# A change to a kernel

A Trainium2 kernel in Tile. Each change is traced through the code before it is run; then its result is given, and at the end why.

## The inputs

From the reference program:

~~~python
D_MODEL = 2048
BATCH = 1
SEQ = 256
DEPTH = 1
CHUNK = 64
SWA_Q_HEADS = 16
SWA_KV_HEADS = 4
SWA_HEAD_DIM = 64
SWA_GROUP = SWA_Q_HEADS // SWA_KV_HEADS
WINDOW = 128
WINDOW_CHUNKS = WINDOW // CHUNK
BAND = (WINDOW_CHUNKS + 1) * CHUNK
SWA_Q_W = SWA_Q_HEADS * SWA_HEAD_DIM
SWA_KV_W = SWA_KV_HEADS * SWA_HEAD_DIM
GDN_HEADS = 8
GDN_HEAD_DIM = 128
GDN_W = GDN_HEADS * GDN_HEAD_DIM
CONV_WIDTH = 4
IN_SIZES = (SWA_Q_W, SWA_KV_W, SWA_KV_W, GDN_W, GDN_W, GDN_W, GDN_W,
            GDN_HEADS, GDN_HEADS, D_MODEL, D_MODEL)
IN_WIDTH = sum(IN_SIZES)
N_GROUPS = 4
EXPERTS_PER_GROUP = 8
N_EXPERTS = N_GROUPS * EXPERTS_PER_GROUP
TOP_K = 2
EXPERT_FF = 512
DEEPNORM_ALPHA = (2 * DEPTH) ** 0.25
DEEPNORM_BETA = (8 * DEPTH) ** -0.25
LN_EPS = 1e-5
RMS_EPS = 1e-6
NEG_INF = -1e30
kernel_name = 'hybrid_swa_gdn_hier_moe_deepnorm_adaln'
_first_inputs = setup_inputs
_narrow_inputs = setup_inputs
~~~

The reference program's inputs, by name, type and shape:

~~~text
x: float32 [1, 256, 2048]
c: float32 [1, 2048]
w_ada: float32 [1, 2048, 12288]
b_ada: float32 [1, 12288]
w_in: float32 [1, 2048, 9744]
conv_w: float32 [1, 4, 3072]
swa_sinks: float32 [1, 16]
gdn_a_log: float32 [1, 8]
gdn_dt_bias: float32 [1, 8]
gdn_norm_w: float32 [1, 128]
w_proj_a: float32 [1, 1024, 2048]
w_proj_b: float32 [1, 1024, 2048]
w_out: float32 [1, 2048, 2048]
ln1_g: float32 [1, 2048]
ln1_b: float32 [1, 2048]
w_router_group: float32 [1, 2048, 4]
b_router_group: float32 [1, 4]
w_router_expert: float32 [1, 2048, 32]
b_router_expert: float32 [1, 32]
w_gate_up: float32 [1, 32, 2048, 1024]
w_down: float32 [1, 32, 512, 2048]
ln2_g: float32 [1, 2048]
ln2_b: float32 [1, 2048]
~~~

## The kernel

This version passes the check below. Parts that the changes do not touch are left out, as marked.

~~~python
import math
from contextlib import ExitStack
import concourse.bass as bass
import concourse.tile as tile
from concourse import mybir
from concourse.bass import ds
from concourse._compat import with_exitstack
F32 = mybir.dt.float32
F32R = mybir.dt.float32r
AF = mybir.ActivationFunctionType
ALU = mybir.AluOpType
AX = mybir.AxisListType
PSUM = bass.MemoryType.PSUM
P = 128
D = 2048
KT = D // P
S = 256
NT = S // P
CH = 64
HQ = 16
GH = 8
HG = 4
# ... lines 23 to 51 left out
_S, SW = _cols((("conv", 96), ("sink", 16), ("alog", 8), ("dt", 8), ("nw", 1), ("wba", 16 * 32)))
_R, RW = _cols((("br", 36), ("wr", 16 * 64)))
@with_exitstack
def tile_block(ctx: ExitStack, tc: tile.TileContext, A: dict, out: bass.AP, dbg=None, upto=99):
    nc = tc.nc
    V, SC, G, T = nc.vector, nc.scalar, nc.gpsimd, nc.tensor
    MUL, ADD, SUB = ALU.mult, ALU.add, ALU.subtract
# ... lines 59 to 73 left out
    gd = up.enter_context(tc.tile_pool(name="gd", bufs=1, side="right"))
# ... lines 75 to 84 left out
    def SM(n):
        o, w = _S[n]
        return sml[:, o:o + w]
    ident, ones = C("ident"), C("ones")
    epsl = cp.tile([P, 1], F32, name="epsl")
    epsr = cp.tile([P, 1], F32, name="epsr")
    G.memset(epsl, LN_EPS)
    G.memset(epsr, RMS_EPS)
    def ln_stats(src, nm):
        st = cp.tile([P, 4, 6], F32, tag="st", name=f"st{nm}", bufs=2)
        for j in range(4):
            V.bn_stats(st[:, j, :], src[:, j * 512:(j + 1) * 512])
        mv = cp.tile([P, 2], F32, tag="mv", name=f"mv{nm}", bufs=4)
        V.bn_aggr(mv, st)
        rs = cp.tile([P, 1], F32, tag="rs", name=f"rs{nm}", bufs=4)
# ... lines 100 to 102 left out
    def ln_affine(dst, src, mu, rs, g, b, cols):
        V.scalar_tensor_tensor(dst[:, cols], src[:, cols], mu, g[:, cols], op0=SUB, op1=MUL)
        V.scalar_tensor_tensor(dst[:, cols], dst[:, cols], rs, b[:, cols], op0=MUL, op1=ADD)
    csil = rb.tile([P, KT], F32, name="csil")
    SC.activation(csil, craw[:, 0:KT], AF.Silu)
    crep = gd.tile([P, KT, 32], F32, name="crep")
    V.tensor_copy(crep, csil.unsqueeze(2).to_broadcast([P, KT, 32]))
# ... lines 110 to 113 left out
    ps_w = pps.enter_context(tc.tile_pool(name="ps_w", bufs=2, space=PSUM))
    ps_a = pps.enter_context(tc.tile_pool(name="ps_a", bufs=1, space=PSUM))
    ps_g = pps.enter_context(tc.tile_pool(name="ps_g", bufs=5, space=PSUM))
    r2 = up.enter_context(tc.tile_pool(name="r2", bufs=1, side=R))
    cmx = gd.tile([P, MW], F32, name="cmx")
    sml = gd.tile([P, SW], F32, name="sml")
    def pg(nm):
        return ps_g.tile([P, 512], F32, tag="g", name=nm)
    def spread(p, src, q):
        n = src.shape[0]
        T.matmul(p, ident[:n, q:q + 1].to_broadcast([n, p.shape[0]]), src, start=True, stop=True)
# ... lines 125 to 130 left out
    def first_mods():
        def use(i, q, mr):
            dst = (sh1c, sc1c)[i][:, 4 * q:4 * q + 4]
            p = pg(f"fc{i}{q}")
            for m in range(4):
                T.transpose(p[:, m * P:(m + 1) * P], mr[:, m * P:(m + 1) * P], ident)
            V.tensor_reduce(dst, p.rearrange("p (m j r) -> p m j r", m=4, j=4)[:, :, :, 0], axis=AX.X, op=ADD)
            V.scalar_tensor_tensor(dst, dst, float(i), craw[:, KT * (i + 1) + 4 * q:KT * (i + 1) + 4 * q + 4],
                                   op0=ADD, op1=ADD)
            if i == 0:
                for k in range(4 * q, 4 * q + 4):
                    V.tensor_scalar(xT[:, k, :], xT[:, k, :], sc1c[:, k:k + 1], sh1c[:, k:k + 1], op0=MUL, op1=ADD)
                    SC.copy(uh[:, k, :], xT[:, k, :])
                    V.tensor_tensor(ul[:, k, :], xT[:, k, :], uh[:, k, :].bitcast(F32), op=SUB)
        late = []
        room = early_room()
        for q in range(4):
            for i in (1, 0):
                pa = pg(f"fa{i}{q}")
                for t in range(4):
                    src = A["w_a01"][(4 * i + q) * 4 + t]
                    if room:
                        w = room.pop(0)
                        nc.sync.dma_start(w, src)
                    else:
                        w = wload(src)
# ... lines 157 to 161 left out
                    if t < 3:
                        yield
                mr = rb.tile([P, 512], F32, tag="mr", name=f"fr{i}{q}")
                SC.copy(mr, pa)
# ... lines 166 to 169 left out
                yield
        if late:
            use(*late.pop())
        yield
    mrs = {}
    def ada_steps(which):
        for i in which:
            acc = r1.tile([P, D], F32, tag="acc", name=f"acc{i}")
            G.memset(acc, 0.0)
            nc.scalar.dma_start(acc[0:1, :], A["b24"][4 * i:4 * i + 4, :].rearrange("(o a) b -> o (a b)", o=1))
            for k in range(KT if i < 5 else KT - LATE):
                w = ada_tile(i, k)
                for hf in range(2):
                    hc = slice(hf * 1024, (hf + 1) * 1024)
                    V.scalar_tensor_tensor(acc[:, hc], w[:, hc], csil[:, k:k + 1], acc[:, hc], op0=MUL, op1=ADD)
                    yield
# ... lines 186 to 190 left out
            for k in late:
                yield
# ... lines 193 to 197 left out
            SC.copy(mr, pa)
# ... lines 199 to 201 left out
            yield
    ada = ada_steps((2, 3, 4, 5))
    def mod_cols(mr, dst, add1):
        p = pg("mc")
        for m in range(4):
            T.transpose(p[:, m * P:(m + 1) * P], mr[:, m * P:(m + 1) * P], ident)
        src = p.rearrange("p (m j r) -> p j m r", m=4, j=4)[:, :, :, 0]
        V.tensor_scalar(dst.rearrange("p (j m) -> p j m", j=4), src, 1.0, float(add1), op0=MUL, op1=ADD)
    uh = r2.tile([P, KT, S], F32R, name="uh")
    ul = r2.tile([P, KT, S], F32R, name="ul")
    sh1c = gd.tile([P, KT], F32, name="sh1c")
    sc1c = gd.tile([P, KT], F32, name="sc1c")
# ... lines 214 to 220 left out
    for t in range(NT):
        x0 = xx[:, t, :]
        mu, rs = ln_stats(x0, f"a{t}")
        V.tensor_scalar(x0, x0, mu, rs, op0=SUB, op1=MUL)
        for kq in range(4):
            p = pg(f"xt{t}{kq}")
            for k in range(4):
                T.transpose(p[:, k * P:(k + 1) * P], x0[:, (4 * kq + k) * P:(4 * kq + k + 1) * P], ident)
            SC.copy(xT[:, 4 * kq:4 * kq + 4, t * P:(t + 1) * P], p.rearrange("p (k s) -> p k s", k=4))
    def split(w, n=1024):
        h = r1.tile([P, n], F32R, tag="wh", name="wh", bufs=3)
        lo = r1.tile([P, n], F32R, tag="wl", name="wl", bufs=2)
        SC.copy(h, w)
        V.tensor_tensor(lo, w, h.bitcast(F32), op=SUB)
        return h, lo
    def mm3(p, a, b, first, last):
        T.matmul(p, a[0], b[0], start=first, stop=False)
        T.matmul(p, a[0], b[1], start=False, stop=False)
        T.matmul(p, a[1], b[0], start=False, stop=last)
    jobs, held = [], {}
    def pieces(todo):
        for m, use in todo:
# ... lines 243 to 247 left out
            def fin(sp, hf, m=m, st=st, use=use):
# ... lines 249 to 252 left out
                for k in range(8):
                    kk = slice(k * P, (k + 1) * P)
                    K = 8 * hf + k
                    mm3(p[:, :S], (h[:, kk], lo[:, kk]), (uh[:, K, :], ul[:, K, :]), K == 0, K == KT - 1)
                    if k % 2 and k < 7:
                        yield
# ... lines 259 to 262 left out
    def quarter(q, dsts):
        for t in range(len(dsts) // 4):
# ... lines 265 to 269 left out
            def fin(sp, hf, t=t):
                h, lo = sp
                p = ps_w.tile([P, 512], F32, tag="ws", name=f"wq{q}{t}{hf}")
                for m in range(2):
                    for k in range(4):
                        kk = slice(k * 256 + m * P, k * 256 + m * P + P)
                        mm3(p[:, m * S:(m + 1) * S], (h[:, kk], lo[:, kk]), (uh[:, 4 * q + k, :], ul[:, 4 * q + k, :]),
                            k == 0, k == 3)
                        if k % 2 and m + k < 4:
                            yield
                dst = dsts[4 * t + 2 * hf].rearrange("p m s -> p (m s)")
                if q == 0:
                    SC.copy(dst, p)
                else:
                    V.tensor_tensor(dst, dst, p, op=ADD)
# ... lines 285 to 289 left out
    def run(chain=None, per=1.0, adas=0.0, steps=None, drain=True, split_at=None):
# ... lines 291 to 293 left out
        for i, (_, fin) in enumerate(todo):
# ... lines 295 to 297 left out
                c += per / 4
                while chain is not None and c >= 1.0:
                    c -= next(chain, None) or 1.0
                a += adas / 4
                while a >= 1.0:
                    next(steps if steps is not None else ada, None)
                    a -= 1.0
                next(sub, None)
            for _ in sub:
                pass
        del jobs[:len(todo)]
        if drain and chain is not None:
            for _ in chain:
                pass
# ... lines 312 to 321 stand in the diff
        baT = gd.tile([P, S], F32, name="baT")
        wba = SM("wba").rearrange("p (k c) -> p k c", k=KT)
        pb = pg("ba")
        for k in range(KT):
            j = 32 * (k % 4)
            T.matmul(pb[j:j + 32, :S], wba[:, k, :], xT[:, k, :], start=(k < 4), stop=(k >= KT - 4))
        V.tensor_copy(baT, pb[:, :S])
        yield
        sel = M("sel")
        p = pg("bat")
        for t in range(NT):
            T.matmul(p[:, 16 * t:16 * t + 16], baT[:, t * P:(t + 1) * P], sel, start=True, stop=True)
        pv = p[:, :32].rearrange("p (t c) -> p t c", t=NT)
        SC.activation(beta, pv[:, :, 0:8], AF.Sigmoid)
        V.tensor_tensor(gg, pv[:, :, 8:16], SM("dt").unsqueeze(1).to_broadcast([P, NT, GH]), op=ADD)
        yield
        e1 = gd.tile([P, NT, GH], F32, name="e1")
        d1 = gd.tile([P, NT, GH], F32, name="d1")
        l1 = gd.tile([P, NT, GH], F32, name="l1")
        zz = gd.tile([P, NT, GH], F32, name="zz")
        ea = gd.tile([P, GH], F32, name="ea")
        V.tensor_scalar(e1, gg, -1.0, None, op0=MUL)
        V.tensor_tensor(e1, e1, gg, op=ALU.min)
        SC.activation(e1, e1, AF.Exp)
        SC.activation(ea, SM("alog"), AF.Exp)
        V.tensor_scalar(l1, e1, 1.0, None, op0=ADD)
        V.tensor_scalar(d1, l1, -1.0, None, op0=ADD)
        SC.activation(l1, l1, AF.Ln)
        V.tensor_scalar(zz, d1, 0.0, None, op0=ALU.is_equal)
        V.tensor_add(d1, d1, zz)
        V.reciprocal(d1, d1)
        V.tensor_tensor(l1, l1, d1, op=MUL)
        V.tensor_add(l1, l1, zz)
        V.tensor_tensor(l1, l1, e1, op=MUL)
        V.tensor_scalar(gg, gg, 0.0, None, op0=ALU.max)
# ... lines 357 to 359 left out
        yield
        for t in range(NT):
            p = pg(f"cu{t}")
            T.matmul(p[:, :GH], M("cum"), gg[:, t, :], start=True, stop=True)
            V.tensor_copy(cum[:, t, :], p[:, :GH])
        yield
        for t in range(NT):
            p = pg(f"cl{t}")
            T.matmul(p[:, 0:GH], M("sell"), cum[:, t, :], start=True, stop=True)
            for c in range(2):
                T.matmul(p[:, GH * (c + 1):GH * (c + 2)], M("selc")[:, c * P:(c + 1) * P], cum[:, t, :],
                         start=True, stop=True)
            V.tensor_tensor(kdw[:, t, :], p[:, 0:GH], cum[:, t, :], op=SUB)
            SC.activation(dec[:, 2 * t:2 * t + 2, :], p[:, GH:3 * GH].rearrange("p (c h) -> p c h", c=2), AF.Exp)
# ... lines 374 to 402 stand in the diff
        def ub(ap):
            return ap.unsqueeze(1).to_broadcast([P, U, 64])
# ... lines 405 to 442 stand in the diff
        for c in range(2):
            T.matmul(pr[64 * c:64 * c + 64, :], ones[64 * c:64 * c + 64, 0:64], dg[64 * c:64 * c + 64],
                     start=True, stop=True)
        yield
        V.tensor_tensor(u3(dg), u3(pr), cgu, op=SUB)
        V.tensor_scalar(dg, dg, 0.0, None, op0=ALU.min)
        SC.activation(dg, dg, AF.Exp)
        G.tensor_tensor(u3(decb), u3(dg), ub(M("incl")), op=MUL)
        G.tensor_tensor(u3(decb), u3(decb), wju, op=MUL)
# ... lines 452 to 465 stand in the diff
        V.tensor_tensor(BT, pk, decb, op=MUL)
        yield
        lev = M("lev").rearrange("p (l i) -> p l i", l=6)
        def each(dst, L, Rr, t):
            for h in range(HG):
                u = t * HG + h
                for c in range(2):
                    r = slice(64 * c, 64 * c + 64)
                    T.matmul(dst[r, 64 * h:64 * h + 64], u3(L)[r, u, :], Rr(u)[r, :], start=True, stop=True)
        def half(ap, t):
            return ap[:, 256 * t:256 * t + 256]
        def hb(ap):
            return ap.unsqueeze(1).to_broadcast([P, HG, 64])
        def h3(ap):
            return ap.rearrange("p (u i) -> p u i", u=HG)
        for l in range(6):
            for t in range(NT):
                py = pg(f"py{gi}{l}{t}")[:, :256]
                each(py, BT, (lambda u: M("id64")) if l == 0 else (lambda u: u3(Tm)[:, u, :]), t)
                V.tensor_tensor(h3(half(Y, t)), h3(py), hb(lev[:, l, :]), op=MUL)
                yield
            for t in range(NT):
                prr = pg(f"prr{gi}{l}{t}")[:, :256]
                each(prr, Y, (lambda u: M("id64")) if l == 0 else (lambda u: u3(Rm)[:, u, :]), t)
                if l == 0:
                    G.tensor_tensor(h3(half(Tm, t)), hb(M("id64")), h3(half(Y, t)), op=SUB)
                    V.tensor_tensor(h3(half(Rm, t)), hb(M("id64")), h3(prr), op=SUB)
                else:
                    if l < 5:
                        pt = pg(f"ptt{gi}{l}{t}")[:, :256]
                        each(pt, Rm, lambda u: u3(Y)[:, u, :], t)
                        V.tensor_tensor(half(Tm, t), half(Tm, t), pt, op=SUB)
# ... lines 498 to 552 stand in the diff
        SC.activation(ssq, ssq, AF.Sqrt, bias=epsr, scale=1.0 / 128)
# ... lines 554 to 560 stand in the diff
    def attn_v():
        for g in range(2):
            p = pg(f"vt{g}")
            for t in range(NT):
                T.transpose(p[:, t * P:(t + 1) * P], a0[:, 10 + g, t * P:(t + 1) * P], ident)
            V.tensor_copy(at["v"][:, :, g * P:(g + 1) * P], p[:, :S].rearrange("p (t c) -> p t c", t=NT))
            yield
    def attn_score(u):
        g, hp = u // 2, u % 2
        s0 = pg(f"s0{u}")
        s1 = [pg(f"s1{u}{b}") for b in range(2)]
        for hh in range(2):
            q = at["q"][:, 4 * g + 2 * hp + hh, :P]
            T.matmul(s0[:, hh * P:(hh + 1) * P], q, at["k0"][:, 0, g, :], start=True, stop=True)
# ... lines 575 to 582 left out
        mx = r2.tile([P, NT, 4], F32, tag="mx", name=f"mx{u}", bufs=2)
        V.tensor_reduce(mx[0:64, 0, :], s0[0:64, :, 0:64], axis=AX.X, op=ALU.max)
        V.tensor_reduce(mx[64:128, 0, :], s0[64:128, :, :], axis=AX.X, op=ALU.max)
        for b in range(2):
            V.tensor_reduce(mx[0:64, 1, 2 * b:2 * b + 2], s1[b][0:64, :, 0:192], axis=AX.X, op=ALU.max)
            V.tensor_reduce(mx[64:128, 1, 2 * b:2 * b + 2], s1[b][64:128, :, 64:256], axis=AX.X, op=ALU.max)
        sk = SM("sink")[:, 4 * u:4 * u + 4]
        nm = r2.tile([P, NT, 4], F32, tag="nm", name=f"nm{u}", bufs=2)
        es = r2.tile([P, NT, 4], F32, tag="es", name=f"es{u}", bufs=2)
        for t in range(NT):
            V.scalar_tensor_tensor(nm[:, t, :], mx[:, t, :], 64 ** -0.5, sk, op0=MUL, op1=ALU.max)
            V.tensor_tensor(es[:, t, :], sk, nm[:, t, :], op=SUB)
        V.tensor_scalar(nm, nm, -1.0, None, op0=MUL)
        Pt = at["P"][:, u % 3, :].rearrange("p (h k) -> p h k", h=4)
        G.memset(Pt[0:64, :, 64:128], 0.0)
        G.memset(Pt[0:64, :, 320:384], 0.0)
        G.memset(Pt[64:128, :, 128:192], 0.0)
        at[u] = Pt
        return s0, s1, nm, es
    def attn_exp(u, s0, s1, nm, es):
        Pt = at[u]
        sm_ = r2.tile([P, NT, 4], F32, tag="sm", name=f"sm{u}", bufs=2)
        SC.activation(es, es, AF.Exp)
        for i in range(4):
            b, hb_ = i // 2, i % 2
            for r0, t, src, k0, k1 in ((0, 0, s0[:, i, :], 0, 64), (64, 0, s0[:, i, :], 0, 128),
                                       (0, 1, s1[b][:, hb_, :], 0, 192), (64, 1, s1[b][:, hb_, :], 64, 256)):
                SC.activation(Pt[r0:r0 + 64, i, t * P + k0:t * P + k1], src[r0:r0 + 64, k0:k1], AF.Exp,
                              bias=nm[r0:r0 + 64, t, i:i + 1], scale=64 ** -0.5,
                              accum_out=sm_[r0:r0 + 64, t, i:i + 1])
            yield
        V.tensor_add(sm_, sm_, es)
        V.reciprocal(sm_, sm_)
        for h in range(4):
            SC.activation(Pt[:, h, P:3 * P], Pt[:, h, P:3 * P], AF.Copy, scale=sm_[:, 1, h:h + 1])
        V.tensor_tensor(Pt[:, :, 0:P], Pt[:, :, 0:P], sm_[:, 0, :].unsqueeze(2).to_broadcast([P, 4, P]), op=MUL)
        yield
    def attn_out(u, hh):
        g, hp = u // 2, u % 2
        h = 2 * hp + hh
        pa, pb = pg(f"pa{u}{hh}"), pg(f"pb{u}{hh}")
        dst = [pa[:, j * P:(j + 1) * P] for j in range(4)] + [pb[:, j * P:(j + 1) * P] for j in range(2)]
        for j in range(6):
            T.transpose(dst[j], at[u][:, 2 * (j // 3) + hh, (j % 3) * P:(j % 3 + 1) * P], ident)
        PT = r2.tile([P, 768], F32, tag="PT", name=f"PT{u}{hh}")
        SC.copy(PT[:, :512], pa)
        SC.copy(PT[:, 512:], pb[:, :256])
        yield
# ... lines 631 to 636 left out
        hilo(oh[0][:, 4 * g + h, :], ol[0][:, 4 * g + h, :], o)
        yield
    def attn():
        at["P"] = r1.tile([P, 3, 1536], F32, tag="G1", name="attP")
        k0 = at["k0"] = r2.tile([P, 2, 2, P], F32, name="k0")
        for half in range(2):
            lo = 64 * half
            G.memset(k0[64 - lo:128 - lo, half], 0.0)
            SC.copy(k0[lo:lo + 64, half], at["k"][lo:lo + 64, :, :P])
        oo = r1.tile([P, 2, 8, S], F32R, tag="M0", name="oA")
        oh[0], ol[0] = oo[:, 0], oo[:, 1]
        for u in range(5):
            if u < 4:
                sc = attn_score(u)
                yield
            if u:
                yield from attn_out(u - 1, 0)
            if u < 4:
                yield from attn_exp(u, *sc)
            if u:
                yield from attn_out(u - 1, 1)
    def seq(*gens):
        for x in gens:
            yield from x
    def few(it, n):
        for _ in range(n):
            next(it, None)
            yield
    a0 = r2.tile([P, KT, S], F32, tag="X1", name="a0")
    at["q"], at["k"], at["v"] = a0[:, 0:8, :], a0[:, 8:10, :], a0[:, 12:14, :]
    szT = gd.tile([P, 8, S], F32, name="szT")
    def z_silu():
        SC.activation(szT, szT, AF.Silu)
        yield
    dsts = [a0[:, i:i + 2, :] for i in range(11)] + [None] + [szT[:, i:i + 2, :] for i in range(7)] + [None]
# ... lines 672 to 679 left out
    for dst, n in ((sml, "small"), (cmx, "cmx")):
        V.tensor_copy(dst[:, 0:1], sh1c[:, 0:1])
        nc.sync.dma_start(dst, A[n])
# ... lines 683 to 691 left out
    def proj_todo(ab, use):
        late = []
        for m in range(KT):
            st = {}
            def sig(ps, m=m, st=st):
                st["g"] = gd.tile([P, S], F32, tag="gt", name=f"gt{ab}_{m}", bufs=3)
                SC.activation(st["g"], ps, AF.Sigmoid)
# ... lines 699 to 702 left out
            def fin(sp, m=m, st=st):
                h, lo = sp
                p = ps_w.tile([P, 512], F32, tag="ws", name=f"pp{ab}{m}")
                for k in range(8):
                    kk = slice(k * P, (k + 1) * P)
                    mm3(p[:, :S], (h[:, kk], lo[:, kk]), (oh[ab][:, k, :], ol[ab][:, k, :]), k == 0, k == 7)
                    if k % 2 and k < 7:
                        yield
                use(m, p[:, :S], st["g"])
            pieces([(44 + 16 * ab + m, sig)])
            late.append((prep, fin))
            if m:
                jobs.append(late.pop(0))
        jobs.append(late.pop(0))
    def use_a(m, p, gt):
        V.tensor_tensor(mga[:, m, :], p, gt, op=MUL)
    def use_b(m, p, gt):
        V.tensor_tensor(gt, p, gt, op=MUL)
        V.tensor_tensor(gt, mga[:, m, :], gt, op=ADD)
        hilo(mh[:, m, :], ml[:, m, :], gt)
    proj_todo(0, use_a)
    run(gdn(1), PER[2], ADA[2])
# ... lines 725 to 737 stand in the diff
    run(out_b(), PER[3], ADA[3])
    up.close()
    mo = ctx.enter_context(tc.tile_pool(name="mo", bufs=1, reuse_waits="tile"))
    x = [mo.tile([P, D], F32, name=f"x{t}") for t in range(NT)]
    for t in range(NT):
        nc.sync.dma_start(x[t], A["x"][t * P:(t + 1) * P, :])
    wm1 = ctx.enter_context(tc.tile_pool(name="wm1", bufs=NW1, reuse_waits="tile"))
    rwx = ExitStack()
    rw = rwx.enter_context(tc.tile_pool(name="rw", bufs=1, side=R, reuse_waits="tile"))
    ahead = []
    def load_ahead():
        n = len(ahead)
        w = wm1.tile([P, 2048], F32, tag="w1", name="w1")
        nc.sync.dma_start(w, A["w_gu"][n])
        ahead.append(w)
    def out_todo():
        for c in range(4):
            ps = []
            for q in range(4):
# ... lines 757 to 763 left out
                def fin(sp, hf, c=c, q=q, ps=ps):
                    h, lo = sp
                    if q == 0 and hf == 0:
                        ps += [pg(f"mx{c}{t}") for t in range(NT)]
                    for k2 in range(2):
                        k = 4 * q + 2 * hf + k2
                        kk = slice(k2 * 512, (k2 + 1) * 512)
                        for t in range(NT):
                            ts_ = slice(t * P, (t + 1) * P)
                            mm3(ps[t], (mh[:, k, ts_], ml[:, k, ts_]), (h[:, kk], lo[:, kk]), k == 0, k == KT - 1)
                            if 2 * k2 + t < 3:
                                yield
                    if q == 3 and hf == 1:
                        evac(c, ps)
# ... lines 778 to 790 left out
    gc = [rw.tile([P, 512], F32, tag="gc", name=f"gc{c}", bufs=2) for c in range(4)]
    l1 = []
    def g1_row(c):
        p = ps_w.tile([P, 512], F32, tag="ws", name=f"g1{c}")
        spread(p, mrs[2], 32 * c)
        SC.copy(gc[c], p)
    wr = RI("wr").rearrange("p (k c) -> p k c", k=KT)
    def router_prep():
# ... lines 799 to 804 left out
        V.tensor_tensor(wr, wr, sc2c.unsqueeze(2).to_broadcast([P, KT, 64]), op=MUL)
        G.memset(wr[:, :, 36:37], 1.0)
        V.tensor_add(wsel, ident[:, 0:37], ident[:, 64:101])
# ... lines 808 to 810 left out
        for j in range(2):
            T.matmul(pb[:, 64 * j:64 * j + 36], rc[:, j:j + 1].to_broadcast([36, P]), ident[:36, :36],
                     start=True, stop=True)
        V.tensor_tensor(br, pb[:, :36], RI("br"), op=ADD)
        V.tensor_scalar(ncs, pb[:, 64:100], -1.0, None, op0=MUL)
    def g2_rows(cs):
        for c in cs:
            p = ps_w.tile([P, 512], F32, tag="ws", name=f"g2{c}")
            spread(p, mrs[5], 32 * c)
            SC.copy(g2b[:, c * 512:(c + 1) * 512], p)
    def evac(c, ps):
        cs = slice(c * 512, (c + 1) * 512)
        for t in range(NT):
            mt = rw.tile([P, 512], F32, tag="mt", name=f"mt{c}{t}", bufs=2)
            V.tensor_tensor(mt, ps[t], gc[c], op=MUL)
            V.scalar_tensor_tensor(x[t][:, cs], x[t][:, cs], ALPHA, mt, op0=MUL, op1=ADD)
            V.bn_stats(sb[:, t, c, :], x[t][:, cs])
# ... lines 828 to 854 left out
    V.tensor_reduce(nb1, l1[1], axis=AX.X, op=ADD)
# ... lines 856 to 858 left out
    def logits(c):
        for k in range(4):
            K = 4 * c + k
            j = 64 * (k % 2)
            T.matmul(pl[j:j + 64, :S], wr[:, K, :], uqs[c][:, k, :], start=(K < 2), stop=(K >= KT - 2))
    for c in range(4):
        cs = slice(c * 512, (c + 1) * 512)
        uq = rw.tile([P, 4, S], F32, tag="uq", name=f"uq{c}", bufs=2)
        for t in range(NT):
            V.scalar_tensor_tensor(x[t][:, cs], x[t][:, cs], mv[:, t, 0:1], l1[0][:, cs], op0=SUB, op1=MUL)
            V.scalar_tensor_tensor(x[t][:, cs], x[t][:, cs], rs[:, t], l1[1][:, cs], op0=MUL, op1=ADD)
            p = pg(f"ut{t}{c}")
            for k in range(4):
                T.transpose(p[:, k * P:(k + 1) * P], x[t][:, (4 * c + k) * P:(4 * c + k + 1) * P], ident)
            SC.copy(uq[:, :, t * P:(t + 1) * P], p.rearrange("p (k s) -> p k s", k=4))
            scr = rw.tile([P, 512], F32, tag="mt", name=f"sq{c}{t}", bufs=2)
            SC.activation(scr, x[t][:, cs], AF.Square, bias=nb1, accum_out=s2[:, t, c:c + 1])
# ... lines 876 to 880 left out
    SC.copy(lt, pl[:, :S])
# ... lines 882 to 887 left out
    V.tensor_reduce(sv[:, :, 0], s2, axis=AX.X, op=ADD)
    py = pl[:, 0:128].rearrange("p (t c) -> p t c", t=NT)[:, :, 36:37]
    V.tensor_scalar(dv, py, 1.0 / D, nb1, op0=MUL, op1=ADD)
    V.tensor_scalar(mv, py, 1.0 / D, None, op0=MUL)
    V.tensor_tensor(dv, dv, dv, op=MUL)
    V.scalar_tensor_tensor(sv, sv, 1.0 / D, dv, op0=MUL, op1=SUB)
    SC.activation(rs, sv, AF.Sqrt, bias=epsl)
    V.reciprocal(rs, rs)
    for t in range(NT):
        V.scalar_tensor_tensor(L[:, t, :], ncs, mv[:, t, 0:1], pl[:, 64 * t:64 * t + 36], op0=MUL, op1=ADD)
        V.scalar_tensor_tensor(L[:, t, :], L[:, t, :], rs[:, t], br, op0=MUL, op1=ADD)
# ... lines 899 to 904 left out
    mo = ctx.enter_context(tc.tile_pool(name="moe", bufs=1, reuse_waits="tile"))
    xh = [mo.tile([P, D], F32, name=f"xh{t}") for t in range(NT)]
    for t in range(NT):
        SC.activation(xh[t], x[t], AF.Identity, bias=nmr[:, t], scale=rs2[:, t])
        g2_rows((2 * t, 2 * t + 1))
    pps.close()
    ps_gu = ctx.enter_context(tc.tile_pool(name="ps_gu", bufs=2, space=PSUM, reuse_waits="tile"))
    ps_d = ctx.enter_context(tc.tile_pool(name="ps_d", bufs=2, space=PSUM, reuse_waits="tile"))
    ps_m = ctx.enter_context(tc.tile_pool(name="ps_m", bufs=2, space=PSUM, reuse_waits="tile"))
# ... lines 914 to 917 left out
    def b3(ap, n):
        return ap.to_broadcast([P, NT, n])
# ... lines 920 to 925 left out
    def tied_max(mxv, q, src, dn, i):
        for t in range(NT):
            V.tensor_reduce(mxv[:, t, :], src[:, t, :], axis=AX.X, op=ALU.max)
        for t in range(NT):
            V.scalar_tensor_tensor(q[:, t, :], src[:, t, :], mxv[:, t, :], C(dn), op0=ALU.is_equal, op1=MUL)
        for t in range(NT):
            V.tensor_reduce(qm[:, i, t:t + 1], q[:, t, :], axis=AX.X, op=ALU.max)
        for t in range(NT):
            V.tensor_scalar(q[:, t, :], q[:, t, :], qm[:, i, t:t + 1], None, op0=ALU.is_equal)
    def over_groups(dst, src):
        for t in range(NT):
            V.tensor_tensor(dst[:, t, :].rearrange("p (g e) -> p g e", g=NGRP),
                            src[:, t, :].unsqueeze(1).to_broadcast([P, NGRP, 8]),
                            og[:, t, :].unsqueeze(2).to_broadcast([P, NGRP, 8]), op=MUL)
    tied_max(mg, og, gl, "d4", 0)
    for t in range(NT):
        V.tensor_tensor(tg[:, t, :].rearrange("p (g e) -> p g e", g=NGRP),
                        L[:, t, 4:36].rearrange("p (g e) -> p g e", g=NGRP),
                        og[:, t, :].unsqueeze(2).to_broadcast([P, NGRP, 8]), op=MUL)
    for t in range(NT):
        V.tensor_reduce(el[:, t, :], tg[:, t, :].rearrange("p (g e) -> p e g", g=NGRP), axis=AX.X, op=ADD)
    tied_max(m1, o1, el, "d8", 1)
    for t in range(NT):
        V.scalar_tensor_tensor(el2[:, t, :], o1[:, t, :], -1e30, el[:, t, :], op0=MUL, op1=ADD)
# ... lines 950 to 953 left out
    for t in range(NT):
# ... lines 955 to 958 left out
        V.scalar_tensor_tensor(pos[:, t, :], msk[:, t, :], -4096.0, p[:, :NE], op0=MUL, op1=ADD)
    eg = sm_tile(4, "eg")
    sg = sm_tile(1, "sg")
    e2 = sm_tile(1, "e2")
    def weights():
        V.tensor_tensor(eg, gl, b3(mg, 4), op=SUB)
        V.tensor_tensor(e2, m2, m1, op=SUB)
# ... lines 966 to 968 left out
        V.scalar_tensor_tensor(sg, e2, 1.0, sg, op0=ADD, op1=MUL)
        V.reciprocal(sg, sg)
        V.tensor_tensor(e2, e2, sg, op=MUL)
        V.tensor_tensor(o1, o1, b3(sg, 8), op=MUL)
        V.tensor_tensor(o2, o2, b3(e2, 8), op=MUL)
# ... lines 974 to 988 left out
        V.tensor_reduce(cmaxf, cnt, axis=AX.X, op=ALU.max)
# ... lines 990 to 1014 left out
    def gather(pr, Gs):
        XT = mo.tile([P, KT, P], F32, tag="XT", name=f"XT{pr}")
        def step(kq):
# ... lines 1018 to 1022 left out
            for k in range(4):
                K = 4 * kq + k
# ... lines 1025 to 1027 left out
                else:
                    SC.activation(XT[:, K, :], p[:, k * P:(k + 1) * P], AF.Identity, bias=sh2c[:, K:K + 1],
                                  scale=sc2c[:, K:K + 1])
# ... lines 1031 to 1047 left out
        V.tensor_tensor(hs, hs, pup, op=MUL)
# ... lines 1049 to 1062 left out
    def down(pr, hT, bk, load):
        GT, ws = bk
        for c in range(4):
            cs = slice(c * 512, (c + 1) * 512)
# ... lines 1067 to 1091 left out
    wm = ctx.enter_context(tc.tile_pool(name="wm", bufs=NW2, side=R, reuse_waits="tile"))
# ... lines 1093 to 1124 left out
    def overflow():
# ... lines 1126 to 1148 left out
        nn = ov.tile([P, 1], mybir.dt.int32, name="ov_n")
        V.tensor_copy(nn, incl[:, NU - 1:NU])
        V.tensor_tensor(incl, incl, need, op=ALU.subtract)
        pid = C("pid")
        V.tensor_scalar(eq, incl, pid, None, op0=ALU.is_equal)
        V.tensor_tensor(eq, eq, need, op=ALU.mult)
# ... lines 1155 to 1172 left out
        with tc.For_i(0, n, 1) as i:
            u = nc.values_load(lui[0:1, ds(i, 1)], engines=[mybir.EngineType.DVE], min_val=0, max_val=NU - 1)
            q = nc.values_load(lpi[0:1, ds(i, 1)], engines=[mybir.EngineType.SP], min_val=0, max_val=NE // 2 - 1)
            p2_ = ov.tile([P, NT, 2], F32, name="ov_p2")
# ... lines 1177 to 1245 left out
        dst, (o, w) = (a, _C[n]) if n in _C else (b, _M[n])
# ... lines 1247 to 1249 left out
    same = (j // CH) == (i // CH)
# ... lines 1251 to 1273 left out
def pack(inp):
# ... lines 1275 to 1290 left out
    for gi in range(2):
# ... lines 1292 to 1300 left out
    sm = np.zeros((P, SW), np.float32)
    ro = np.zeros((P, RW), np.float32)
    def put(n, v):
        dst, (o, wd) = (sm, _S[n]) if n in _S else (ro, _R[n])
# ... lines 1305 to 1346 left out
~~~

## The check

Each version is built for the chip and then run in the instruction-level simulator with its race detector on. The run must end, and the outputs must be finite and agree with the reference within bounds. A version can fail by a data race, a semaphore race, a deadlock, NaN or inf, wrong values, a read of memory that it has not written, or a refusal by the build. The simulator fills memory that was never written with NaN and refuses most reads of bytes that still belong to an earlier tile. Tile gives a tile its slot at its first write; tiles of one tag take their slots in the order in which the code first writes them, while other ready work may be reordered; a deadlock over slots is found when the kernel is built. The race detector takes semaphore waits and drains, with what follows from them, as order. Queue order serves between TensorE's matmuls and transposes, except in the row-tile case below; on another engine it does not order a compute instruction's write after an earlier compute instruction's read, whatever the distance. It also counts as data races, when nothing orders them, two engines on one PSUM bank and 32-partition quadrant, reads included; two matmuls from different row tiles of one tiling mode into one bank and quadrant; and two Pool instructions in which different Q7 cores both read or both write the same 16 partitions, the cores being counted from each operand's start partition. A wait on an engine's compute instruction covers its earlier compute instructions. Most reads of SBUF or PSUM bytes last written under another tensor's name are refused, padding included.

## Change 1, to the kernel above

~~~diff
--- before.py
+++ after.py
@@ -312,10 +312,11 @@
     def hilo(h, lo, src):
         SC.copy(h, src)
         V.tensor_tensor(lo, src, h.bitcast(F32), op=SUB)
-    beta = gd.tile([P, NT, GH], F32, name="beta")
-    cum = gd.tile([P, NT, GH], F32, name="cum")
-    ecum = gd.tile([P, NT, GH], F32, name="ecum")
-    kdw = gd.tile([P, NT, GH], F32, name="kdw")
+    gates4 = gd.tile([P, 4, NT, GH], F32, name="gates4")
+    beta, cum, ecum, kdw = [gates4[:, q] for q in range(4)]
+    gc4 = gd.tile([P, 4 * NT, 2, 2, 2], F32, name="gc4")
+    def by_chunk(q, gi):
+        return gc4[:, NT * q:NT * q + NT, :, gi].rearrange("p t c e -> p (t c) e")
     dec = gd.tile([P, 2 * NT, GH], F32, name="dec")
     def gates():
         gg = gd.tile([P, NT, GH], F32, name="gg")
@@ -374,29 +375,46 @@
         SC.activation(ecum, cum, AF.Exp)
         V.tensor_scalar(kdw, kdw, 0.0, None, op0=ALU.min)
         SC.activation(kdw, kdw, AF.Exp)
+        yield
+        p = pg("sw")[:, :8 * GH].rearrange("p (q h) -> p q h", h=GH)
+        gq = gates4.rearrange("p q t h -> p (q t) h")
+        for a in range(2):
+            T.matmul(p[64 * a:64 * a + 64], ident[:, 64 - 64 * a:128 - 64 * a], gq, start=True, stop=True)
+        for a in range(2):
+            r = slice(64 * a, 64 * a + 64)
+            for c, src in ((a, gq), (1 - a, p)):
+                V.tensor_copy(gc4[r, :, c], src[r].rearrange("p q (g a e) -> p q a g e", g=2, a=2)[:, :, a])
     conv = SM("conv").rearrange("p (m i) -> p m i", i=4)
     U = NT * HG
     g0s = [None, None]
     o_t = [None, None]
+    def units(g0, j):
+        return g0[:, 4 * j:4 * j + 4, :].rearrange("p h s -> p (h s)").rearrange("p (e c a i) -> p e c a i", e=2, c=4, a=2)
+    cys = [gd.tile([P, S], F32, name=f"cs{j}") for j in range(2)]
+    for cy in cys:
+        G.memset(cy[:, 0:1], 0.0)
     def conv_todo(gi):
         g0s[gi] = r2.tile([P, 16, S], F32, tag=f"X{2 - gi}", name=f"G0{gi}")
         def use(m, ps):
             mi = 12 * gi + m
-            y = g0s[gi][:, m, :]
+            y = units(g0s[gi], m // 4)[:, m % 2, :, m % 4 // 2, :]
             raw = gd.tile([P, S], F32, tag="cy", name=f"cy{mi}", bufs=2)
+            sm = cys[m % 2]
             SC.copy(raw, ps)
-            SC.activation(y, ps, AF.Copy, scale=conv[:, mi, 3:4])
-            for sft in (1, 2, 3):
-                V.scalar_tensor_tensor(y[:, sft:], raw[:, :S - sft], conv[:, mi, 3 - sft:4 - sft], y[:, sft:],
+            SC.activation(sm[:, 1:], ps[:, :S - 1], AF.Copy, scale=conv[:, mi, 2:3])
+            for sft in (2, 3):
+                V.scalar_tensor_tensor(sm[:, sft:], raw[:, :S - sft], conv[:, mi, 3 - sft:4 - sft], sm[:, sft:],
                                        op0=MUL, op1=ADD)
+            V.scalar_tensor_tensor(y, raw.rearrange("p (c i) -> p c i", c=4), conv[:, mi, 3:4],
+                                   sm.rearrange("p (c i) -> p c i", c=4), op0=MUL, op1=ADD)
         return [(20 + 12 * gi + m, lambda ps, m=m: use(m, ps)) for m in range(12)]
     def gdn(gi):
         h0 = gi * HG
         g0 = g0s[gi]
-        qk, vT = g0[:, 0:8, :], g0[:, 8:12, :]
-        kd = g0[:, 12:16, :].rearrange("p h s -> p (h s)").rearrange("p (t h d) -> p t h d", t=NT, h=HG)
+        qs, ks, vs = [units(g0, j) for j in range(3)]
+        kd = g0[:, 12:16, :].rearrange("p h s -> p (h s)").rearrange("p (u d) -> p u d", u=U)
         g1 = r1.tile([P, 1024 + 7 * 512], F32, tag="G1", name=f"G1{gi}")
-        vt = g1[:, 0:1024].rearrange("p (t h d) -> p t h d", t=NT, h=HG)
+        vt = g1[:, 0:1024].rearrange("p (u d) -> p u d", u=U)
         b5 = [g1[:, 1024 + 512 * j:1536 + 512 * j] for j in range(7)]
         def u3(ap):
             return ap.rearrange("p (u i) -> p u i", u=U)
@@ -405,38 +423,41 @@
         for j in (1, 0, 2):
             SC.activation(g0[:, 4 * j:4 * j + 4, :], g0[:, 4 * j:4 * j + 4, :], AF.Silu)
         yield
-        nn = gd.tile([P, 2, NT, HG], F32, tag="nn", name=f"nn{gi}")
-        rn = gd.tile([P, 2, NT, HG], F32, tag="rn", name=f"rn{gi}", bufs=2)
+        nn = gd.tile([P, 2, U], F32, tag="nn", name=f"nn{gi}")
+        rn = gd.tile([P, 2, U], F32, tag="rn", name=f"rn{gi}", bufs=2)
+        cg, bg, eg_, kg = [gd.tile([P, U], F32, tag=n, name=f"{n}{gi}") for n in ("cg", "bg", "eg", "kg")]
+        for q, dst in enumerate((bg, cg, eg_, kg)):
+            V.tensor_copy(dst.rearrange("p (c e) -> p c e", e=2), by_chunk(q, gi))
+        def turn(p, src, t):
+            for n in range(4):
+                T.transpose(p[:, n * P:(n + 1) * P], src[:, n % 2, 2 * t + n // 2].rearrange("p a i -> p (a i)"), ident)
         scr = gd.tile([P, P], F32, tag="scr", name=f"scr{gi}")
         for t in range(NT):
             for j in range(2):
                 p = pg(f"nt{gi}{t}{j}")
-                for h in range(HG):
-                    T.transpose(p[:, h * P:(h + 1) * P], qk[:, 4 * j + h, t * P:(t + 1) * P], ident)
-                for h in range(HG):
-                    SC.activation(scr, p[:, h * P:(h + 1) * P], AF.Square, accum_out=nn[:, j, t, h:h + 1])
+                turn(p, (qs, ks)[j], t)
+                for n in range(4):
+                    SC.activation(scr, p[:, n * P:(n + 1) * P], AF.Square, accum_out=nn[:, j, 4 * t + n:4 * t + n + 1])
                 if j:
-                    V.tensor_copy(kd[:, t], p.rearrange("p (h d) -> p h d", h=HG))
+                    V.tensor_copy(kd[:, 4 * t:4 * t + 4], p.rearrange("p (u d) -> p u d", u=4))
             yield
         SC.activation(nn, nn, AF.Sqrt, bias=epsr)
         V.reciprocal(rn, nn)
-        wj = gd.tile([P, NT, HG], F32, tag="wj", name=f"wj{gi}")
-        wk = gd.tile([P, NT, HG], F32, tag="wk", name=f"wk{gi}")
+        wj = gd.tile([P, U], F32, tag="wj", name=f"wj{gi}")
+        wk = gd.tile([P, U], F32, tag="wk", name=f"wk{gi}")
         V.tensor_tensor(wj, rn[:, 1], rn[:, 1], op=MUL)
-        V.tensor_tensor(wj, wj, beta[:, :, h0:h0 + HG], op=MUL)
-        V.tensor_tensor(wk, wj, kdw[:, :, h0:h0 + HG], op=MUL)
-        for t in range(NT):
-            G.tensor_tensor(kd[:, t], kd[:, t], wk[:, t, :].unsqueeze(2).to_broadcast([P, HG, P]), op=MUL)
+        V.tensor_tensor(wj, wj, bg, op=MUL)
+        V.tensor_tensor(wk, wj, kg, op=MUL)
+        for t in range(NT):
+            us = slice(4 * t, 4 * t + 4)
+            G.tensor_tensor(kd[:, us], kd[:, us], wk[:, us].unsqueeze(2).to_broadcast([P, 4, P]), op=MUL)
             p = pg(f"vv{gi}{t}")
-            for h in range(HG):
-                T.transpose(p[:, h * P:(h + 1) * P], vT[:, h, t * P:(t + 1) * P], ident)
-            V.tensor_tensor(vt[:, t], p.rearrange("p (h d) -> p h d", h=HG),
-                            nn[:, 1, t, :].unsqueeze(2).to_broadcast([P, HG, P]), op=MUL)
-        yield
-        cg = gd.tile([P, NT, HG], F32, tag="cg", name=f"cg{gi}")
-        V.tensor_copy(cg, cum[:, :, h0:h0 + HG])
-        cgu = cg.rearrange("p t h -> p (t h)").unsqueeze(2).to_broadcast([P, U, 64])
-        wju = wj.rearrange("p t h -> p (t h)").unsqueeze(2).to_broadcast([P, U, 64])
+            turn(p, vs, t)
+            V.tensor_tensor(vt[:, us], p.rearrange("p (u d) -> p u d", u=4),
+                            nn[:, 1, us].unsqueeze(2).to_broadcast([P, 4, P]), op=MUL)
+        yield
+        cgu = cg.unsqueeze(2).to_broadcast([P, U, 64])
+        wju = wj.unsqueeze(2).to_broadcast([P, U, 64])
         dg, decb = b5[0], b5[1]
         V.tensor_tensor(u3(dg), ub(M("id64")), cgu, op=MUL)
         pr = pg(f"pr{gi}")
@@ -452,14 +473,12 @@
         qkT, BT, Rm, Tm, Y = b5[2], b5[3], b5[4], b5[5], b5[6]
         pk = pg(f"pk{gi}")
         pq = pg(f"pq{gi}")
-        for t in range(NT):
-            for h in range(HG):
-                u = t * HG + h
-                for c in range(2):
-                    cs = slice(t * P + 64 * c, t * P + 64 * c + 64)
-                    r = slice(64 * c, 64 * c + 64)
-                    T.matmul(u3(pk)[r, u, :], qk[:, 4 + h, cs], qk[:, 4 + h, cs], start=True, stop=True)
-                    T.matmul(u3(pq)[r, u, :], qk[:, 4 + h, cs], qk[:, h, cs], start=True, stop=True)
+        for u in range(U):
+            q_, k_ = qs[:, u % 2, u // 2], ks[:, u % 2, u // 2]
+            for a in range(2):
+                r = slice(64 * a, 64 * a + 64)
+                T.matmul(u3(pk)[r, u, :], k_[:, a], k_[:, a], start=True, stop=True)
+                T.matmul(u3(pq)[r, u, :], k_[:, a], q_[:, a], start=True, stop=True)
         yield
         V.tensor_tensor(qkT, pq, decb, op=MUL)
         G.tensor_tensor(u3(decb), u3(decb), ub(M("strict")), op=MUL)
@@ -498,55 +517,54 @@
                     V.tensor_tensor(half(Rm, t), half(Rm, t), prr, op=SUB)
                 yield
         f = lambda ap: ap.rearrange("p (h d) -> p h d", h=HG)
-        X, Vn, St = f(b5[0]), f(b5[1]), f(b5[5])
-        o = gd.tile([P, NT, HG, P], F32, tag="o", name=f"o{gi}", bufs=2)
+        f2 = lambda ap: ap[:, :2 * P].rearrange("p (e d) -> p e d", e=2)
+        X, Vn, St = f2(b5[0]), f2(b5[1]), f(b5[5])
+        o = gd.tile([P, U, P], F32, tag="o", name=f"o{gi}", bufs=2)
         o_t[gi] = o
+        heads = [(e + 2 * a, slice(64 * a, 64 * a + 64), e) for e in range(2) for a in range(2)]
         for ci in range(2 * NT):
-            t, c = ci // 2, ci % 2
-            r = slice(64 * c, 64 * c + 64)
-            cs = slice(t * P + 64 * c, t * P + 64 * c + 64)
-            eb = ecum[r, t, h0:h0 + HG].unsqueeze(2).to_broadcast([64, HG, P])
+            us = slice(2 * ci, 2 * ci + 2)
+            eb = eg_[:, us].unsqueeze(2).to_broadcast([P, 2, P])
             if ci:
-                p1 = f(pg(f"ks{gi}{ci}"))
-                p3 = f(pg(f"qs{gi}{ci}"))
-                for h in range(HG):
-                    T.matmul(p1[r, h, :], qk[:, 4 + h, cs], St[:, h, :], start=True, stop=True)
-                V.tensor_tensor(X[r], p1[r], eb, op=MUL)
-                V.tensor_tensor(X[r], vt[r, t], X[r], op=SUB)
-                for h in range(HG):
-                    T.matmul(p3[r, h, :], qk[:, h, cs], St[:, h, :], start=True, stop=True)
-                V.tensor_tensor(o[r, t], p3[r], eb, op=MUL)
-                xs = X[r]
+                p1 = f2(pg(f"ks{gi}{ci}"))
+                p3 = f2(pg(f"qs{gi}{ci}"))
+                for h, r, e in heads:
+                    T.matmul(p1[r, e, :], ks[:, e, ci, h // 2], St[:, h, :], start=True, stop=True)
+                V.tensor_tensor(X, p1, eb, op=MUL)
+                V.tensor_tensor(X, vt[:, us], X, op=SUB)
+                for h, r, e in heads:
+                    T.matmul(p3[r, e, :], qs[:, e, ci, h // 2], St[:, h, :], start=True, stop=True)
+                V.tensor_tensor(o[:, us], p3, eb, op=MUL)
+                xs = X
                 yield
             else:
-                xs = vt[r, t]
-            p2_ = f(pg(f"vn{gi}{ci}"))
-            for h in range(HG):
-                T.matmul(p2_[r, h, :], u3(Rm)[r, t * HG + h, :], xs[:, h, :], start=True, stop=True)
-            SC.copy(Vn[r], p2_[r])
+                xs = vt[:, us]
+            p2_ = f2(pg(f"vn{gi}{ci}"))
+            for h, r, e in heads:
+                T.matmul(p2_[r, e, :], u3(Rm)[r, 2 * ci + e, :], xs[r, e, :], start=True, stop=True)
+            SC.copy(Vn, p2_)
             yield
             if ci < 2 * NT - 1:
                 p4 = f(pg(f"ds{gi}{ci}"))
-                for h in range(HG):
-                    T.matmul(p4[:, h, :], kd[r, t, h, :], Vn[r, h, :], start=True, stop=True)
+                for h, r, e in heads:
+                    T.matmul(p4[:, h, :], kd[r, 2 * ci + e, :], Vn[r, e, :], start=True, stop=True)
                 if ci:
                     G.tensor_tensor(St, St, dec[:, ci, h0:h0 + HG].unsqueeze(2).to_broadcast([P, HG, P]), op=MUL)
                     V.tensor_tensor(St, St, p4, op=ADD)
                 else:
                     V.tensor_copy(St, p4)
-            p5 = f(pg(f"po{gi}{ci}"))
-            for h in range(HG):
-                T.matmul(p5[r, h, :], u3(qkT)[r, t * HG + h, :], Vn[r, h, :], start=True, stop=True)
+            p5 = f2(pg(f"po{gi}{ci}"))
+            for h, r, e in heads:
+                T.matmul(p5[r, e, :], u3(qkT)[r, 2 * ci + e, :], Vn[r, e, :], start=True, stop=True)
             if ci:
-                V.tensor_tensor(o[r, t], o[r, t], p5[r], op=ADD)
+                V.tensor_tensor(o[:, us], o[:, us], p5, op=ADD)
             else:
-                V.tensor_copy(o[r, t], p5[r])
+                V.tensor_copy(o[:, us], p5)
             yield
-        ssq = gd.tile([P, NT, HG], F32, tag="ssq", name=f"ssq{gi}")
-        rq = gd.tile([P, NT, HG], F32, tag="rq", name=f"rq{gi}")
-        for t in range(NT):
-            for h in range(HG):
-                SC.activation(scr, o[:, t, h, :], AF.Square, accum_out=ssq[:, t, h:h + 1])
+        ssq = gd.tile([P, U], F32, tag="ssq", name=f"ssq{gi}")
+        rq = gd.tile([P, U], F32, tag="rq", name=f"rq{gi}")
+        for u in range(U):
+            SC.activation(scr, o[:, u, :], AF.Square, accum_out=ssq[:, u:u + 1])
         V.tensor_scalar(rq, rn[:, 0], 128 ** -0.5, None, op0=MUL)
         V.tensor_tensor(ssq, ssq, rq, op=MUL)
         V.tensor_tensor(ssq, ssq, rq, op=MUL)
@@ -554,7 +572,8 @@
         V.reciprocal(ssq, ssq)
         V.tensor_tensor(ssq, ssq, rq, op=MUL)
         for t in range(NT):
-            G.tensor_tensor(o[:, t], o[:, t], ssq[:, t, :].unsqueeze(2).to_broadcast([P, HG, P]), op=MUL)
+            us = slice(4 * t, 4 * t + 4)
+            G.tensor_tensor(o[:, us], o[:, us], ssq[:, us].unsqueeze(2).to_broadcast([P, 4, P]), op=MUL)
         yield
     at = {}
     oh, ol = [None, None], [None, None]
@@ -725,13 +744,17 @@
     def out_b():
         oo = r2.tile([P, 2, 8, S], F32R, tag="X1", name="oB")
         oh[1], ol[1] = oo[:, 0], oo[:, 1]
-        for j in range(8):
+        for j in range(4):
             p = pg(f"ot{j}")
-            for t in range(NT):
-                T.transpose(p[:, t * P:(t + 1) * P], o_t[j // HG][:, t, j % HG, :], ident)
-            V.scalar_tensor_tensor(szT[:, j, :], p[:, :S], SM("nw"), szT[:, j, :], op0=MUL, op1=MUL)
-            hilo(oh[1][:, j, :], ol[1][:, j, :], szT[:, j, :])
-            yield
+            for ci in range(2 * NT):
+                T.transpose(p[:, ci * P:(ci + 1) * P], o_t[j // 2][:, 2 * ci + j % 2, :], ident)
+            p = p.rearrange("p (c a i) -> p a c i", c=2 * NT, a=2)
+            for a in range(2):
+                h = HG * (j // 2) + 2 * a + j % 2
+                sz = szT[:, h, :].rearrange("p (c i) -> p c i", c=2 * NT)
+                V.scalar_tensor_tensor(sz, p[:, a], SM("nw"), sz, op0=MUL, op1=MUL)
+                hilo(oh[1][:, h, :], ol[1][:, h, :], szT[:, h, :])
+                yield
     mh = r1.tile([P, KT, S], F32R, tag="M0", name="mh")
     ml = r1.tile([P, KT, S], F32R, tag="G1", name="ml")
     proj_todo(1, use_b)
~~~

### Trace

1. The hunks, in order.
- H1: beta, cum, ecum, kdw become views of `gates4` [P,4,2,8]; new `gc4` [P,8,2,2,2]; `by_chunk`.
- H2a: end of `gates`: PSUM tile "sw" (tag g), two matmuls against slices of `ident`, four copies into `gc4`.
- H2b: `units` view; two tiles `cys`, column 0 memset; the conv accumulates in `sm`, then writes `y`; `kd`, `vt` indexed by unit.
- H3: `nn`, `rn`, `wj`, `wk` become [.., U]; new tags cg, bg, eg, kg; `turn` transposes.
- H4: `pk`, `pq` matmuls by unit u and half a.
- H5: chunk loop: `X`, `Vn` [P,2,128]; `heads`; matmuls into p1, p3, p2_, p4, p5.
- H6: final scaling of `o` by unit slices.
- H7: `out_b`: four tiles of four transposes, two heads each.

2. H1, H2a. `p = pg("sw")[:, :64]` is [128,8,8]; `gq` is [128,8,8].
- a=0: lhsT `ident[:, 64:128]`, output partitions 0-63 receive gq rows 64-127. a=1: `ident[:, 0:64]`, partitions 64-127 receive rows 0-63.
- Both contract over 128 rows and write different quadrants, so each start=True clears only its own quadrants.
- Is `gates4` fully written first? beta by the Sigmoid, cum by the t loop, kdw by the SUB, ecum by the Exp, all earlier in `gates`.
- Copies: a=0 writes `gc4[0:64,:,0]` from gq and `gc4[0:64,:,1]` from p; a=1 writes c=1 from gq and c=0 from p. All four blocks are written. Source head is 4g+2a+e, shape [64,8,2,2] on both sides.
- Result: partition 64a+i, chunk 2t+c holds token i of head 4g+2a+e.
- `by_chunk`: q stride 8, c stride 4, size 2, so `(t c)` merges (8 = 2·4). It yields [P,4,2], unit u = 2·chunk+e.

3. H2b. `units` strides: e 512, c 128, a 64, i 1, covering 1024 elements. For m: e = m%2, a = m%4//2, so head m%4 = 2a+e, as in step 2. The four m of a group fill the group.
- Is `sm` read unwritten? Column 0 is the memset zero and is never rewritten, since the writes are `sm[:, 1:]`, `sm[:, 2:]`, `sm[:, 3:]`. Columns 1-255 come from the Copy activation.
- Taps: shift 1 uses index 2, shift 2 index 1, shift 3 index 0, shift 0 index 3, the same as before. Reuse of `cys[m % 2]` is an ordinary write after read on one tile, which Tile orders with a semaphore.
- `kd` occupies `g0[:, 12:16]`, outside the three `units` groups.

4. H3. The order `(bg, cg, eg_, kg)` matches q = beta, cum, ecum, kdw. The lines that run `gates` before `gdn(0)` are left out.
- `turn`: n=0, t=0 reads e=0, chunk 0; n=3, t=1 reads e=1, chunk 3, unit 7 = 4t+n. The `(a i)` merge is 128 contiguous elements, and the output partition is 64a+i.
- The new tags have one slot each. The last reader of `eg0` is inside `gdn(0)`, and `run` drains its chain, so `gdn(1)` waits on nothing behind itself.
- `kd[:, 0:4]`, `kd[:, 4:8]`, `vt`, `nn` are written in full before they are read. The GpSimd multiply has SBUF operands only.

5. H4. `k_[:, a]` is [128,64] from partition 0, so both halves use the full-height row tile and differ only in output partitions 0-63 or 64-127. Queue order serves. The untouched `each` writes `dst[r]` from operands at `r`, so each row tile keeps to its own quadrants; its units t·4+h are independent blocks and fit the new numbering.

6. H5, p1, p3, p2_, p5. `heads` = [(0, 0:64, 0), (2, 64:128, 0), (1, 0:64, 1), (3, 64:128, 1)].
- p1, p3: lhsT `ks[:, e, ci, h // 2]` for p1 and `qs[:, e, ci, h // 2]` for p3, both [128,64], and rhs `St[:, h, :]` [128,128] start at partition 0. One row tile. `St` is first read at ci=1, after `V.tensor_copy(St, p4)` at ci=0.
- p2_, p5: operands at `r`, output at `r`. Row tile 0 writes quadrants 0-1, row tile 64 writes quadrants 2-3 of the bank. No quadrant is shared.
- `SC.copy(Vn, p2_)` reads [128,2,128], which the four matmuls fill.

7. H5, p4. The line is `T.matmul(p4[:, h, :], kd[r, 2 * ci + e, :], Vn[r, e, :], start=True, stop=True)`. `p4 = f(pg(...))` is one [128,512] fp32 tile: 2 KiB per partition, one bank. With ci=0:
- h=0: operands at partitions 0-63, K=64, M=128; output partitions 0-127, bytes 0-511.
- h=2: operands at 64-127; output partitions 0-127, bytes 1024-1535.
- h=1: operands at 0-63; bytes 512-1023.
- h=3: operands at 64-127; bytes 1536-2047.
- Are these different row tiles? The Trainium skill, "TensorE: Matmul & The Clock Gate", states that the row position follows the start partition of lhsT and rhs. The rows therefore alternate 0, 64, 0, 64, all in one tiling mode (64 rows, 128 columns).
- Same bank and quadrant? Every one of the four writes all four quadrants of the one bank. The Trainium skill, "PSUM — Partial Sum Buffer", states that different row tiles must not access one bank at the same time, that software has to synchronise them, and that disjoint columns do not avoid a collision.
- In the old loop `r` was fixed for the whole chunk, so the four writes into `p4` came from one row tile, and each chunk took a fresh tile. That property is what the change removes.

8. Does anything order h=0 before h=2? The four matmuls stand back to back with no instruction between them. Their inputs `kd` and `Vn` are complete before the first: h=0 waits on the single `SC.copy(Vn, p2_)`, which also satisfies h=2. No other engine's instruction depends on h=0 and feeds h=2, since `V.tensor_copy(St, p4)` comes after all four. Tile gives two TensorE instructions queue order only, and the check accepts queue order on TensorE except across row tiles. The pair is unordered at gi=0, ci=0, again at ci=1 and ci=2; ci=3 skips the block by `ci < 2 * NT - 1`.

9. H6, H7. `ssq`, `rq`, `rn[:, 0]` are all [P,8]. In `out_b`, j=0 transposes units 0, 2, 4, 6 of group 0, giving columns (chunk, a, i). Heads: j=0 gives 0, 2; j=1 gives 1, 3; j=2 gives 4, 6; j=3 gives 5, 7. Each of the eight is written once. `sz` and `p[:, a]` are both [128,4,64], with one PSUM input.

10. Space. Pool `gd` grows by 2·1024 bytes for `cys`, 256 for `gc4` and about 100 for the new tags. The total cannot be formed from the printed lines.

11. Weighing. The layout, values and first writes close in steps 2 to 6 and 9. The build could refuse on space or on a view, but nothing printed shows that. The fault of steps 7 and 8 does not depend on the schedule: matmuls from row tiles 0 and 64 write the same bank and quadrants of `ds00` with queue order alone. The forecast is a data race, a PSUM bank conflict, met at the first state update of `gdn(0)`.

Verdict before the run: it fails with a data race (chance of passing: 6 in 100).

### Result

The version failed with a data race.

~~~text
PsumBankConflict: PSUM bank conflict (core 0): PE WRITE(ds00_4208) and the earlier PE WRITE(ds00_4208) both use PSUM bank 6, partitions 0-31, and nothing orders them: the earlier instruction is PE instruction #2705 and engine PE is only synchronized with PE instructions through #2686. PSUM collision: two Tensor Engine matmuls from different row tiles (stationary operands at SBUF partitions 0 and 64, tiling mode 64x128) write the same PSUM bank quadrant (partitions 0-127 and 0-127) without ordering. The PE array runs different row tiles of one tiling mode concurrently; on trn2 this is NRT error 1004 (PSUM_COLLISION) at 4 or more fp32 columns per matmul and silently wrong sums at 1-2 columns.
Prior Instruction I-4209 :  PE Matmult wait:S[Activation_49]>=320 out=[dt.float32@ds00_4208_set:[[512, 128], [1, 128]]] in=[dt.float32@G10_3039_set+1536:[[4608, 64], [1, 128]], dt.float32@G00_1445_set+3072:[[4096, 64], [1, 128]]] start_tensor_calc=True stop_tensor_calc=True tile_size=(64, 128) tile_position=(0, 0) 
Current Instruction I-4210 :  PE Matmult out=[dt.float32@ds00_4208_set+256:[[512, 128], [1, 128]]] in=[dt.float32@G10_3039_set+296448:[[4608, 64], [1, 128]], dt.float32@G00_1445_set+265216:[[4096, 64], [1, 128]]] start_tensor_calc=True stop_tensor_calc=True tile_size=(64, 128) tile_position=(64, 0) 
~~~

## Trying a fix

Steps 7 and 8 found this fault: instructions I-4209 and I-4210 are h=0 and h=2 at ci=0, stationary operands at partitions 0 and 64, both writing ds00_4208 in bank 6. A repair must give each row tile its own PSUM tile.

~~~diff
--- before.py
+++ after.py
@@ -546,12 +546,14 @@
             yield
             if ci < 2 * NT - 1:
-                p4 = f(pg(f"ds{gi}{ci}"))
+                p4 = [f2(pg(f"ds{gi}{ci}{a}")) for a in range(2)]
                 for h, r, e in heads:
-                    T.matmul(p4[:, h, :], kd[r, 2 * ci + e, :], Vn[r, e, :], start=True, stop=True)
+                    T.matmul(p4[h // 2][:, e, :], kd[r, 2 * ci + e, :], Vn[r, e, :], start=True, stop=True)
                 if ci:
                     G.tensor_tensor(St, St, dec[:, ci, h0:h0 + HG].unsqueeze(2).to_broadcast([P, HG, P]), op=MUL)
-                    V.tensor_tensor(St, St, p4, op=ADD)
+                    for a in range(2):
+                        V.tensor_tensor(St[:, 2 * a:2 * a + 2], St[:, 2 * a:2 * a + 2], p4[a], op=ADD)
                 else:
-                    V.tensor_copy(St, p4)
+                    for a in range(2):
+                        V.tensor_copy(St[:, 2 * a:2 * a + 2], p4[a])
             p5 = f2(pg(f"po{gi}{ci}"))
             for h, r, e in heads:
~~~

Each live PSUM tile owns a bank, so the row tiles at 0 and 64 no longer share one. Tile a carries heads 2a and 2a+1, which match `St[:, 2a:2a+2]`. The new demand is one more tile of tag g, with five slots; both state tiles are freed by Vector reads that need no later tile, so a deadlock is unlikely. The main doubt is a second fault further on, in values or in left-out lines. Chance of passing: 87 in 100.

The patched version passed the check.

The run passed, in the simulator and not on a chip, and with it the doubt about a second fault or a deadlock over the five slots. The patch cures the fault: the row tiles at 0 and 64 no longer share a bank. It gives up one more slot of tag g per state update and splits the Vector update in two. "must give each row tile its own PSUM tile" is too strong, since a wait between the row tiles would also order them.

## Why change 1 failed

The deciding rule stands in the message and in the Trainium skill, "PSUM — Partial Sum Buffer": different row tiles of one tiling mode must not write one bank and quadrant unsynchronised, and queue order does not suffice.

A chip would be harmed too: the skill page reports error 1004 from 4 fp32 columns per matmul, and these write 128 (not run on a chip).

The trace in hindsight. Steps 7 and 8 decided it.

Step 1 lists `cg` among the new tags, which is false: the earlier kernel already had a tile of that tag and size, so only `bg`, `eg` and `kg` are new. The "about 100" of step 10 is right as growth: three [P,8] fp32 tags are 96 bytes.

Step 4 rested on left-out lines for `gates` before `gdn(0)`. The failing run got past the build, which settles the space and view doubts of step 11; the patched version, altered only at `p4` and the `St` updates that read it, supports steps 2 to 6 and 9 in the simulator.

To carry over. When a change moves matmul operands onto different start partitions, list for each matmul its operand start partition and its output bank and quadrants; matmuls from different row tiles of one tiling mode whose outputs share a quadrant of one bank need separate banks, or a wait or an explicit drain between them, since disjoint columns and queue order do not protect them.
